# A change to a kernel

A Trainium2 kernel in Tile. Each change is traced through the code before it is run; then its result is given, and at the end why.

## The inputs

From the reference program:

~~~python
D_MODEL = 1024
BATCH = 1
SEQ = 256
DEPTH = 2
ATT_HEADS = 8
ATT_HEAD_DIM = 64
ATT_WIDTH = ATT_HEADS * ATT_HEAD_DIM
IDX_HEADS = 4
IDX_DIM = 64
TOPK_MAX = 256
Q_BLOCK = 128
M_HEADS = 4
M_HEAD_DIM = 128
M_WIDTH = M_HEADS * M_HEAD_DIM
CHUNK = 128
CONV_K = 4
D_FF = 2816
ROPE_THETA = 10000.0
EPS = 1e-6
IN_SIZES = (ATT_WIDTH, ATT_HEAD_DIM, ATT_HEAD_DIM, IDX_HEADS * IDX_DIM, IDX_DIM, IDX_HEADS, 2 * M_WIDTH, M_WIDTH, M_WIDTH, M_HEADS, M_HEADS)
IN_COLS = ATT_WIDTH + 2 * ATT_HEAD_DIM + IDX_HEADS * IDX_DIM + IDX_DIM + IDX_HEADS + 4 * M_WIDTH + 2 * M_HEADS
HEAD_DIM = 64
BLOCK_Q = 128
NEG_INF = -1e30
NORM_EPS = 1e-6
DA_HEADS = 4
DA_QK = DA_HEADS * 2 * HEAD_DIM
DA_V = DA_HEADS * 2 * HEAD_DIM
GRID_W = 64
NA_HEADS = 4
NA_WIDTH = NA_HEADS * HEAD_DIM
NA_WIN_ROWS = 8
NA_WIN_COLS = 16
DIL_CONFIGS = ((128, 1), (512, 4), (2048, 16))
DIL_GROUPS = 3
DIL_HEADS = 4
DIL_WIDTH = DIL_GROUPS * DIL_HEADS * HEAD_DIM
DIL_OUT = DIL_HEADS * HEAD_DIM
def setup_inputs(seed=0):
    out = dict(first_inputs(seed))
    for name, value in second_inputs(seed + 1).items():
        if name != "x":
            out[name + "_2"] = value
    return out
def setup_inputs(seed=0):
    import zlib
    import numpy as np
    out = dict(_drawn_inputs(seed))
    spreads = {}
    factors = {'conv_b': 3.434,
     'q_norm': 4.907,
     'k_norm': 5.29,
     'm_norm': 2.984,
     'ffn2_norm': 2.941,
     'mix_norm_g_2': 8.0,
     'ffn_norm_g_2': 4.126,
     'da_lambda_2': 5.318,
     'da_subln_g_2': 8.0,
     'na_rpb_2': 8.0,
     'router_group_b_2': 8.0,
     'router_expert_b_2': 6.783,
     'final_norm_g_2': 2.836}
    for name, (base, spread) in spreads.items():
        noise = np.random.default_rng([zlib.crc32(name.encode()), seed]).standard_normal(out[name].shape)
        drawn = base * np.exp(spread * noise) if base else spread * noise
        out[name] = jnp.asarray(drawn.astype(out[name].dtype))
    for name, factor in factors.items():
        out[name] = (out[name] * factor).astype(out[name].dtype)
    return out
~~~

## The kernel

This version passes the check below. Parts that the changes do not touch are left out, as marked.

~~~python
# ... lines 1 to 5 stand in the diff
from concourse import mybir
F32 = mybir.dt.float32
F32R = mybir.dt.float32r
AF = mybir.ActivationFunctionType
ALU = mybir.AluOpType
S = 256
D = 1024
KT = 8
DFF = 2816
EPS = 1e-6
RING = 5
SPL = 4
BIG = 7
LA = 2
ADA_STEPS = 2 * KT + 4
# ... lines 21 to 68 left out
    return bass.AP(tensor=t.tensor, offset=t.offset + off, ap=[list(d) for d in dims])
class Ctx:
    pass
def setup(es, tc, aps):
# ... lines 73 to 75 left out
    es.enter_context(tc.manual_schedule())
    c.const = es.enter_context(tc.tile_pool(name="const", bufs=1))
    c.ring = es.enter_context(tc.tile_pool(name="ring", bufs=RING))
# ... lines 79 to 96 stand in the diff
    cv = lambda n: t[:, CO[n][1]:CO[n][1] + CO[n][2]]
    if i == 0:
        c.ident = cv("ident")
# ... lines 100 to 113 left out
def mm(c, out, lhsT, rhs, start, stop):
    c.nc.tensor.matmul(out, lhsT, rhs, start=start, stop=stop, skip_group_check=True)
class WStream:
    def __init__(self, c, items):
        self.c, self.items = c, items
        self.ready, self.loaded, self.pos = [], [], 0
        self.then, self.end = None, len(items)
# ... lines 121 to 132 left out
    def fill(self, n):
        nc = self.c.nc
        while len([r for r in self.ready if type(r) is tuple]) < n and (self.loaded or self.pos < self.end):
            if not self.loaded:
                self.load()
            raw, a, b, step = self.loaded.pop(0)
            if not step:
                self.ready.append(raw)
                continue
            for r in range(0, a, step):
                o, e = r * b, step * b
                pair = self.c.spl.tile([128, 2048], F32R, name="pair")
                hi, lo = pair[:, 0:1024], pair[:, 1024:2048]
                nc.scalar.copy(hi[:, :e], raw[:, o:o + e])
                nc.vector.tensor_sub(lo[:, :e], raw[:, o:o + e], hi[:, :e])
                self.ready.append((hi, lo))
    def get(self):
        self.fill(LA + 1)
        return self.ready.pop(next(i for i, r in enumerate(self.ready) if type(r) is tuple))
    def get_raw(self):
        n = LA + 1
        while all(type(r) is tuple for r in self.ready):
            self.fill(n)
            n += 1
        return self.ready.pop(next(i for i, r in enumerate(self.ready) if type(r) is not tuple))
class Side:
    def __init__(self):
        self.tasks = []
    def add(self, g):
        self.tasks.append(g)
        return g
    def tick(self, n=1):
        for _ in range(n):
# ... lines 166 to 171 left out
        while self.tasks if g is None else g in self.tasks:
            self.tick()
def pipe(units, width=2):
    units, active, free = list(units), [], True
# ... lines 176 to 188 left out
def sum_squares(c, eng, ssum, sqs):
    nc = c.nc
    for b in range(4):
        sq = ssum if b == 0 else sqs[b % len(sqs)]
        nc.scalar.square(sq, c.x[:, 2 * b:2 * b + 2])
# ... lines 194 to 218 stand in the diff
    nc.scalar.copy(r, p[:, :S])
    return rc, r
def ffn_items(wg, wu, wd, extra=()):
# ... lines 222 to 225 left out
    for p in range(np_):
        out += [gu(wg, p), gu(wu, p)]
        if p:
            out.append(dn(p - 1))
    out.append(dn(np_ - 1))
    n, total = ADA_STEPS * (len(extra) // KT), 2 * len(out) - 3
    for r in reversed(range(len(extra))):
        step = (r // KT) * ADA_STEPS + 2 * (r % KT)
# ... lines 234 to 245 stand in the diff
        count = 0
        def tick():
            nonlocal count
            total = 6 * NP - 3
            for _ in range(min(n_extra, n_extra * (count + 1) // total) - min(n_extra, n_extra * count // total)):
                next(extra, None)
            count += 1
# ... lines 253 to 259 stand in the diff
                    for kk in range(4):
                        k = half * 4 + kk
                        for f in range(2):
                            o = t[:, f * 256:(f + 1) * 256]
                            w = slice(kk * 256 + f * 128, kk * 256 + f * 128 + 128)
                            mm(c, o, hi[:, w], c.xh[:, k], k == 0 and f == 0, False)
                            mm(c, o, hi[:, w], c.xl[:, k], False, False)
# ... lines 267 to 273 stand in the diff
            nc.vector.tensor_mul(v(gt), v(gp), rb)
            nc.scalar.activation(gt, gt, AF.Silu)
            ut = pool.tile([128, 512], F32, name="ut", bufs=1)
            nc.vector.tensor_mul(v(ut), v(up), rb)
            nc.vector.tensor_mul(ut, ut, gt)
            hh = pool.tile([128, 512], F32R, name="hh")
            hl = pool.tile([128, 512], F32R, name="hl")
            nc.scalar.copy(hh, ut)
            nc.vector.tensor_sub(hl, ut, hh)
            hs[p] = (hh, hl)
        def down(p):
            hh, hl = hs.pop(p)
            for f in range(2):
                hi, lo = ws.get()
                sl = slice(f * 256, f * 256 + 256)
                for m in range(8):
                    o = acc[m // 2][:, (m % 2) * 256:(m % 2) * 256 + 256]
# ... lines 291 to 314 stand in the diff
P1 = dict(gate_b=(0, 8), qn=(8, 64), qns=(72, 64), kn=(136, 64), kns=(200, 64), m_norm=(264, 512),
          conv_w=(776, 32), conv_b=(808, 8))
P1W = 816
def mixer1_items(w, wif, wout):
    out = []
    rows = lambda h: slice(h * 512, h * 512 + 512)
# ... lines 321 to 331 left out
def proj_tok(c, ws, ncols, tick, done=None):
    ps = [c.bank("wk") for _ in range(2)]
    for j in range(4):
        hi, lo = ws.get()
# ... lines 336 to 348 left out
def proj_feat(c, ws, tick, done=None):
    p = c.bank("wk")
    per, nk, xh, xl = 4, KT, c.xh, c.xl
    for j in range(2):
        hi, lo = ws.get()
        for kk in range(per):
            k = j * per + kk
            for f in range(2):
# ... lines 357 to 360 left out
                mm(c, o, lo[:, w], xh[:, k], False, k == nk - 1)
        if j and done:
            done(p)
        tick()
    return p
def pe_t(c, out, in_):
    n = in_.shape[0]
    c.nc.tensor.transpose(out, in_, c.ident[:n, :n])
# ... lines 369 to 393 stand in the diff
        tI = T([128, 4, S], "tI")
        qT = T([128, 4, S], "qT")
# ... lines 396 to 398 left out
        def index():
            z = tb[:, :, 128:448].rearrange("p t (h d) -> p t h d", d=64)
            ra = T4((2, 5, 64)).rearrange("p (t h d) -> p t h d", t=2, h=5)
# ... lines 402 to 540 left out
        hs = T([128, 2, 4], "hs")
        att = T([128, 4, S], "att")
# ... lines 543 to 619 left out
        at = side.add(attention())
# ... lines 621 to 682 left out
        def mlstm_out(t):
# ... lines 684 to 710 left out
            for h in range(4):
                o = hn[:, t, h * 128:h * 128 + 128]
                nc.scalar.activation(o, nus[h // 2][:, h % 2, 0:128], AF.Copy, scale=den[:, h:h + 1])
                junk = T([128, 128], "e0", 4)
                nc.scalar.activation(junk, nus[h // 2][:, h % 2, 0:128], AF.Square, scale=den[:, h:h + 1],
                                     accum_out=hs[:, t, h:h + 1])
# ... lines 717 to 746 left out
        acc = [pa() for _ in range(4)]
        side.add(pipe([mlstm_out(0), mlstm_out(1)]))
        for h in range(2):
            for n in range(2):
                for j in range(2):
                    hi, lo = ws.get()
                    for kk in range(2):
                        k = h * 4 + j * 2 + kk
                        for m in range(4):
                            o = acc[n * 2 + m // 2][:, (m % 2) * 256:(m % 2) * 256 + 256]
                            w = slice(kk * 512 + m * 128, kk * 512 + m * 128 + 128)
                            mm(c, o, hi[:, w], yh[:, k], k == 0 and m % 2 == 0, False)
                            mm(c, o, hi[:, w], yl[:, k], False, False)
# ... lines 760 to 768 stand in the diff
    return [([(w[k * 128:k * 128 + 128, None, cb * 2048:cb * 2048 + 2048], 0, 1, 0, 2048)], 1, 2048, 0)
            for cb in cbs for k in range(KT)]
def silu_c(c, pool, cc):
    nc = c.nc
    cs = pool.tile([128, 8], F32, name="cs", bufs=1)
    nc.scalar.activation(cs, cc, AF.Tanh, scale=0.5)
# ... lines 775 to 824 left out
    for mp in range(4):
# ... lines 826 to 828 left out
def mixer2_items(w, pa_, pn, pd, wout):
# ... lines 830 to 834 left out
    G = 4608
# ... lines 836 to 838 left out
    dn = lambda mp: ([(rr(wout[mp * 256:mp * 256 + 256, :]), 0, 2, 0, 1024)], 2, 1024, 1)
    gates = lambda mp: [feat(G + (mp * 3 + b) * 256) for b in range(3)]
    out += gates(0) + gates(1)
    for mp in range(4):
        out.append(proj(mp))
        if mp + 2 < 4:
            out += gates(mp + 2)
# ... lines 846 to 882 stand in the diff
            nc.vector.scalar_tensor_tensor(c.xl[:, k - 1], hs.pop(k - 1), shift[:, k - 1:k], c.xh[:, k - 1],
                                           op0=ALU.add, op1=ALU.subtract)
def split(c, hi, lo, src):
    c.nc.scalar.copy(hi, src)
    c.nc.vector.tensor_sub(lo, src, hi)
def mixer2_consts(c, pool, l, par, mod, lam_init):
    nc = c.nc
    T = lambda shape, name: pool.tile(shape, F32, name=f"{name}{l}", bufs=1)
    P = lambda n: par[:, P2[n][0]:P2[n][0] + P2[n][1]]
    G = T([128, 8], "G")
# ... lines 893 to 897 left out
    nc.vector.tensor_reduce(ls, lp, axis=mybir.AxisListType.X, op=ALU.add)
    nc.scalar.activation(ls, ls, AF.Exp)
    lam = T([128, 1], "lam")
    nc.vector.scalar_tensor_tensor(lam, ls[:, 0:1], lam_init, ls[:, 1:2], op0=ALU.add, op1=ALU.subtract)
# ... lines 902 to 908 stand in the diff
    pw = lambda: c.bank("wk")
# ... lines 910 to 916 stand in the diff
        oh[n] = keep.tile([128, k, S], F32R, name="oh" + n)
        ol[n] = keep.tile([128, k, S], F32R, name="ol" + n)
    gts = {}
    def gate_items(mp):
        for b in range(3):
            g = gts[mp, b] = keep.tile([128, 512], F32, name="gate", bufs=6)
            proj_feat(c, ws, tick, lambda p: nc.scalar.activation(g, p, AF.Tanh, scale=0.5))
# ... lines 924 to 930 stand in the diff
                r = T([128, 2, S], "rot", 10)
                u = T([128, 2, S], "nm", 3)
                ps = bass.AP(tensor=p.tensor, offset=p.offset + S, ap=[list(p.ap[0]), [-S, 2], [1, S]])
                nc.vector.scalar_tensor_tensor(r, p, scale, c.cosf[:, None, :].to_broadcast([128, 2, S]),
                                               op0=ALU.mult, op1=ALU.mult)
                nc.vector.scalar_tensor_tensor(u, ps, scale, c.sinf, op0=ALU.mult, op1=ALU.mult)
                nc.vector.tensor_add(r, r, u)
                have[name] = r
            proj_feat(c, ws, tick, done)
        def values(name):
            def done(ps):
                v = T([128, 2, 512], name[0:1] + "v", 1 if name == "av" else 2)
                nc.scalar.copy(v[:, 0], ps[0])
                nc.vector.tensor_copy(v[:, 1], ps[1])
                have[name] = v
            proj_tok(c, ws, 512, tick, done)
        def plain(name, scale):
            def done(p):
                r = T([128, 2, S], "rot", 10)
                nc.scalar.activation(r.rearrange("p a s -> p (a s)"), p, AF.Copy, scale=scale)
                have[name] = r
# ... lines 952 to 956 left out
        def diff(g):
            yield from wait(("q", g), ("k", g))
# ... lines 959 to 976 left out
            for m in range(4):
                e.append(T([128, 2, S], "e", 6))
                for t in range(2):
                    nc.scalar.activation(e[m][:, t], lg[m][:, t * 256:t * 256 + 256], AF.Exp, bias=mx[:, m, t:t + 1],
                                         accum_out=sm[:, m, t:t + 1])
                if m == 1:
                    yield
            yield from wait("av")
# ... lines 985 to 1029 left out
        def dilated(t):
            yield from wait(*[(n, g) for n in "qk" for g in range(2, 5)])
# ... lines 1032 to 1053 left out
            yield from wait("v0", "v1")
# ... lines 1055 to 1084 left out
        def neigh(j):
            yield from wait("qn", "kn")
# ... lines 1087 to 1101 left out
            for i in range(2):
                e.append(T([128, 2, S], "e", 6))
                for t in range(2):
                    nc.vector.tensor_tensor_reduce(e[i][:, t], lg[i][:, t * 256:t * 256 + 256], nab[2 * j + i][:, t], -1.0, 3.0e38,
                                                   ALU.add, ALU.min, mx[:, i, t:t + 1])
                    nc.scalar.activation(e[i][:, t], e[i][:, t], AF.Exp, scale=-1.0, bias=mx[:, i, t:t + 1],
                                         accum_out=sm[:, i, t:t + 1])
# ... lines 1109 to 1133 left out
        at = side.add(pipe([diff(0), diff(1), dilated(0), dilated(1), neigh(0), neigh(1)]))
# ... lines 1135 to 1148 left out
    acc = [pa() for _ in range(4)]
    def merge(mp):
        ps = [px(), px(), pw()]
        ks = [("a", k, 0) for k in range(4)] + [("n", k, 1) for k in range(2)] + [("d", k, 2) for k in range(2)]
        for half in range(2):
            hi, lo = ws.get()
            for kk in range(4):
                n, k, b = ks[half * 4 + kk]
                last = k == (3 if n == "a" else 1)
# ... lines 1158 to 1168 left out
        mh = keep.tile([128, 512], F32R, name="mh", bufs=2)
        ml = keep.tile([128, 512], F32R, name="ml", bufs=2)
        nc.scalar.activation(mh, m[0], AF.Copy, scale=0.5)
        nc.vector.scalar_tensor_tensor(ml, m[0], 0.5, mh, op0=ALU.mult, op1=ALU.subtract)
        return mh, ml
    def down(mp, mh, ml):
        for f in range(2):
            hi, lo = ws.get()
            sl = slice(f * 256, f * 256 + 256)
            for m in range(8):
                o = acc[m // 2][:, (m % 2) * 256:(m % 2) * 256 + 256]
# ... lines 1180 to 1186 stand in the diff
        if mp + 2 < 4:
            gate_items(mp + 2)
# ... lines 1189 to 1198 stand in the diff
    pos = np.arange(S)
    r, cl = pos // 64, pos % 64
    lo = np.clip(cl - 8, 0, 48)
    dr = r[None, :] - r[:, None] + 7
    dc = cl[None, :] - cl[:, None] + 15
    ok = (cl[None, :] >= lo[:, None]) & (cl[None, :] < lo[:, None] + 16)
# ... lines 1205 to 1208 left out
NE = 32
# ... lines 1210 to 1212 left out
class ExpertSlots:
    def __init__(self, c, w1, w3, w2, big):
        self.c = c
        self.w = (w1, w3, w2)
        seq = [("u", 0, i) for i in range(4)]
        for e in range(1, NE):
            seq += [("u", e, i) for i in range(4)] + [("d", e - 1, i) for i in range(2)]
        self.seq = seq + [("d", NE - 1, i) for i in range(2)]
        b = [big] * BIG
        turn = [c.ring] * RING + [c.spl] * SPL + b
        n, rest = divmod(len(self.seq) - BIG, len(turn))
        self.pools = b + turn * n + ([c.spl] * SPL + b)[:rest]
        self.slots = len(turn)
        self.tiles, self.pos, self.used = {}, 0, 0
    def fetch(self, kind, e, i, t):
        nc = self.c.nc
        w1, w3, w2 = self.w
# ... lines 1230 to 1246 left out
    def get(self, kind, e, i):
        t = self.tiles.pop((kind, e, i))
        return t
    def done(self, n=1):
        self.used += n
        self.pump()
def expert_up(c, p, x, slots):
    for k in range(KT):
        v = slots(k // 2).rearrange("p (k a c) -> p k a c", k=2, a=2)
        for h in range(2):
            mm(c, p[64 * h:64 * h + 64, :].rearrange("p (a c) -> p a c", a=2), x[:, k],
               v[:, k % 2, :, 256 * h:256 * h + 256], k == 0, k == KT - 1)
def expert_act(c, pool, p):
    s = pool.tile([128, 256], F32, name="sg", bufs=2)
    c.nc.scalar.activation(s, p[:, 0:256], AF.Silu)
    h = pool.tile([128, 256], F32, name="hm", bufs=2)
# ... lines 1263 to 1276 stand in the diff
            mm(c, p[64 * f:64 * f + 64, :], ht[:, r % 2, 64 * (r // 2):64 * (r // 2) + 64],
               v[:, r % 2, 512 * f:512 * f + 512], r == 0, r == 3)
# ... lines 1279 to 1281 left out
def scatter(c, acc, y, st, first, last):
    for f in range(4):
        for h in range(2):
            k = 4 * h + f
            r = slice(64 * h, 64 * h + 64)
# ... lines 1287 to 1293 stand in the diff
        pe_t(c, p[:, t * 128:t * 128 + 128], w)
    st = pool.tile([128, S], F32, name="st", bufs=3)
    c.nc.scalar.copy(st, p[:, 0:S])
    return st
def affine(c, on_act, out, in_, scale, shift):
    if on_act:
        c.nc.scalar.activation(out, in_, AF.Identity, scale=scale, bias=shift)
    else:
        c.nc.vector.tensor_scalar(out, in_, scale, shift, op0=ALU.mult, op1=ALU.add)
def router_weights(c, pool, par, mod, wr, rcol, G):
# ... lines 1304 to 1328 stand in the diff
    for b in range(2):
        for t in range(2):
            nc.scalar.activation(hh[:, t, b * 512:b * 512 + 512], pt[2 * t + b], AF.Copy, scale=rc[:, t:t + 1])
    def onehot(v, n, name):
        m = T([128, 2], name + "m")
        V.tensor_reduce(m, v, axis=X, op=ALU.max)
        mb = m[:, :, None].to_broadcast([128, 2, n])
        e = T([128, 2, n], name + "e")
        V.tensor_tensor(e, v, mb, op=ALU.is_equal)
        V.scalar_tensor_tensor(e, e, -64.0, c.iota[:, None, 0:n].to_broadcast([128, 2, n]), op0=ALU.mult, op1=ALU.add)
        f = T([128, 2], name + "f")
        V.tensor_reduce(f, e, axis=X, op=ALU.min)
# ... lines 1341 to 1351 left out
    V.tensor_reduce(le, l48.rearrange("p t g e -> p t e g"), axis=X, op=ALU.add)
    o1, m1 = onehot(le, 8, "a")
    V.scalar_tensor_tensor(le, o1, NEG, le, op0=ALU.mult, op1=ALU.add)
    o2, m2 = onehot(le, 8, "b")
    oh = [T([128, 2, 4, 8], "oh0"), T([128, 2, 4, 8], "oh1")]
    for o, e in zip(oh, (o1, o2)):
        V.tensor_mul(o, ogb, e[:, :, None, :].to_broadcast([128, 2, 4, 8]))
# ... lines 1359 to 1365 stand in the diff
    mm(c, p[:, 32:64], one, ohs[:, 0], False, True)
    mm(c, p[:, 64:96], one, ohs[:, 0], True, False)
    mm(c, p[:, 64:96], one, ohs[:, 1], False, True)
    for b in range(2):
        for t in range(2):
            o = slice(b * 512, b * 512 + 512)
            V.scalar_tensor_tensor(hl[:, t, o], pt[2 * t + b], rc[:, t:t + 1], hh[:, t, o], op0=ALU.mult, op1=ALU.subtract)
    pos = T([128, 2, 32], "pos")
# ... lines 1374 to 1377 left out
    mosti = T([128, 1], "mosti", dt=I32)
# ... lines 1379 to 1407 left out
    V.tensor_reduce(pg, eg, axis=X, op=ALU.add)
    w1 = T([128, 2], "w1")
    V.scalar_tensor_tensor(w1, d, 1.0, pg, op0=ALU.add, op1=ALU.mult)
    V.reciprocal(w1, w1)
    w2 = T([128, 2], "w2")
    V.tensor_mul(w2, d, w1)
    wm = T([128, 2, 32], "wm")
# ... lines 1415 to 1417 left out
    acc = [c.bank("acc") for _ in range(4)]
    xe = {0: T([128, KT, 256], "xe", 2)}
    for _ in gather(gt, 256, xe[0]):
# ... lines 1421 to 1423 left out
    for e in range(NE + 2):
        if e < NE:
# ... lines 1426 to 1430 left out
            up = pw()
            expert_up(c, up, xe[e // 4][:, :, (e % 4) * CAP:(e % 4 + 1) * CAP], lambda i: tiles[i])
            es_.done(4)
            if e == NE - 1:
                more()
            hms[e] = expert_act(c, pool, up)
            sts[e] = weighted(c, pool, lambda t: pos[:, t, e:e + 1], lambda t: wm[:, t, e:e + 1])
            next(nxt, None)
        if 1 <= e <= NE:
            ht = expert_t(c, pool, hms.pop(e - 1))
        if e >= 2:
            scatter(c, acc, ys.pop(e - 2), sts.pop(e - 2), e == 2, e == NE + 1)
        if 1 <= e <= NE:
            dt_ = [es_.get("d", e - 1, i) for i in range(2)]
            ys[e - 1] = expert_down(c, pool, ht, lambda i: dt_[i])
# ... lines 1446 to 1456 stand in the diff
    n = nc.values_load(mosti[0:1, 0:1], min_val=0, max_val=S)
    with tc.If(n > CAP):
        with tc.For_i(0, NE, 1) as e:
            tiles = [big.tile([128, 2048], F32, name="raw") for _ in range(6)]
            for i in range(4):
                v = tiles[i].rearrange("p (k a c) -> p k a c", k=2, a=2)
                for a, w in enumerate((w1, w3)):
                    nc.sync.dma_start(v[:, :, a], w[bass.ds(e, 1), i * 256:i * 256 + 256].rearrange("o (k p) c -> p (o k) c", p=128))
            for i in range(2):
                nc.sync.dma_start(tiles[4 + i].rearrange("p (k c) -> p k c", k=2),
                                  w2[bass.ds(e, 1), i * 256:i * 256 + 256].rearrange("o (k p) c -> p (o k) c", p=128))
# ... lines 1468 to 1474 stand in the diff
                    nc.vector.tensor_scalar(g, c.iota[:, 0:CAP], pr[:, t:t + 1], None, op0=ALU.is_equal)
                    gt.append(g)
                for k in range(KT):
                    o = p[:, k * CAP:(k + 1) * CAP]
                    for t in range(2):
                        mm(c, o, hh[:, t, k * 128:k * 128 + 128], gt[t], k == 0 and t == 0, False)
                        mm(c, o, hl[:, t, k * 128:k * 128 + 128], gt[t], False, t == 1)
# ... lines 1482 to 1497 stand in the diff
                nc.vector.tensor_copy(a[:, :, 0:31], tmp[:, :, 0:31])
PG = dict(ffn1=0, mix=16, ffn2=32, final=48, c=56)
def program(tc, a):
    nc = tc.nc
    with ExitStack() as es:
        c = setup(es, tc, a)
        K = c.const
        fs = es.enter_context(ExitStack())
        pool = fs.enter_context(tc.tile_pool(name="first", bufs=1, side="right", reuse_waits="tile"))
        c.x = pool.tile([128, KT, S], F32, name="x0")
# ... lines 1508 to 1511 left out
        gain = lambda n, l=0: g[:, PG[n] + 8 * l:PG[n] + 8 * l + 8]
        par2 = [K.tile([128, P2W], F32, name=f"par2_{l}") for l in range(2)]
        mod = [K.tile([128, 48], F32, name=f"mod{l}") for l in range(2)]
        items = []
        cbs = [[(0, 0), (0, 1)], [(0, 2)], [(1, 0), (1, 1)], [(1, 2)]]
# ... lines 1517 to 1525 left out
        ws = WStream(c, items)
        ws.end = ends[0]
        par1 = [pool.tile([128, P1W], F32, name="par1", bufs=1)]
        load_consts(c, 1, pool)
        for l in range(2):
            nc.gpsimd.dma_start(par2[l], a["par2"][l])
        cs = silu_c(c, pool, gain("c"))
# ... lines 1533 to 1554 stand in the diff
            with ExitStack() as le:
                st = {}
                def open_slots():
                    big = le.enter_context(tc.tile_pool(name="big", bufs=BIG, side="right", reuse_waits="tile"))
# ... lines 1559 to 1582 stand in the diff
    rows = lambda t: np.broadcast_to(t.reshape(1, -1), (128, t.size))
    cols = lambda t: t.reshape(-1, 128).T
    halves = lambda t: np.concatenate([t[32:], t[:32]])
    o = {}
    o["x"] = c_(v["x"][0].T.reshape(KT, 128, S).transpose(1, 0, 2))
# ... lines 1588 to 1627 left out
~~~

## The check

Each version is built for the chip and then run in the instruction-level simulator with its race detector on. The run must end, and the outputs must be finite and agree with the reference within bounds. A version can fail by a data race, a semaphore race, a deadlock, NaN or inf, wrong values, a read of memory that it has not written, or a refusal by the build. The simulator fills memory that was never written with NaN and refuses most reads of bytes that still belong to an earlier tile. Tile gives a tile its slot at its first write; tiles of one tag take their slots in the order in which the code first writes them, while other ready work may be reordered; a deadlock over slots is found when the kernel is built.

## Change 1, to the kernel above

~~~diff
--- before.py
+++ after.py
@@ -1,5 +1,5 @@
 import math
-from contextlib import ExitStack, contextmanager
+from contextlib import ExitStack
 import numpy as np
 import concourse.bass as bass
 import concourse.tile as tile
@@ -79,18 +79,23 @@
     c.spl = es.enter_context(tc.tile_pool(name="spl", bufs=SPL))
     c.xh = c.const.tile([128, KT, S], F32R, name="xh")
     c.xl = c.const.tile([128, KT, S], F32R, name="xl")
+    ps = es.enter_context(tc.tile_pool(name="ps", bufs=1, space=bass.MemoryType.PSUM, reuse_waits="tile"))
+    c.bank = lambda tag="wk": ps.tile([128, 512], F32, name=tag, bufs=4 if tag == "acc" else 2)
+    turn = iter(())
+    def either():
+        nonlocal turn
+        t = next(turn, None)
+        if t is None:
+            turn = iter(("ax",))
+            t = "wk"
+        return c.bank(t)
+    c.either = either
     load_consts(c, 0, c.const)
     c.ones = c.const.tile([128, 1], F32, name="ones")
     nc.vector.memset(c.ones, 1.0)
     c.nhalf = c.const.tile([128, 32], F32, name="nhalf")
     nc.gpsimd.memset(c.nhalf, -0.5)
     return c
-@contextmanager
-def banks(c, wk=4, acc=4, ax=0):
-    with c.tc.tile_pool(name="ps", bufs=1, space=bass.MemoryType.PSUM, reuse_waits="tile") as pool:
-        n = dict(wk=wk, acc=acc, ax=ax)
-        c.bank = lambda tag="wk": pool.tile([128, 512], F32, name=tag, bufs=n[tag])
-        yield
 def load_consts(c, i, pool):
     t = pool.tile([128, CW[i]], F32, name=f"cst{i}")
     c.nc.gpsimd.dma_start(t, c.a[f"cst{i}"])
@@ -194,25 +199,25 @@
         if b:
             eng.tensor_add(ssum, ssum, sq)
     return ssum
-def prep_norm(c, g, ssum, sqs):
+class Scaled:
+    def __init__(self, c, g):
+        self.c, self.g = c, g
+    def done(self, k):
+        c, g = self.c, self.g[:, k:k + 1]
+        c.nc.scalar.activation(c.xh[:, k], c.x[:, k], AF.Copy, scale=g)
+        c.nc.vector.scalar_tensor_tensor(c.xl[:, k], c.x[:, k], g, c.xh[:, k], op0=ALU.mult, op1=ALU.subtract)
+    def pe(self):
+        pass
+def finish_norm(c, pool, ssum, tags):
     nc = c.nc
-    for k in range(KT):
-        nc.scalar.activation(c.xh[:, k], c.x[:, k], AF.Copy, scale=g[:, k:k + 1])
-        nc.vector.scalar_tensor_tensor(c.xl[:, k], c.x[:, k], g[:, k:k + 1], c.xh[:, k],
-                                       op0=ALU.mult, op1=ALU.subtract)
-    return sum_squares(c, nc.gpsimd, ssum, sqs)
-def finish_norm(c, pool, ssum, row=True):
-    nc = c.nc
-    p = c.bank("wk")
+    p = c.bank(tags[0])
     for t in range(2):
         for i in range(2):
             mm(c, p[:, t:t + 1], ssum[:, i, t * 128:t * 128 + 128], c.ones[:, 0:1], i == 0, i == 1)
     rc = pool.tile([128, 2], F32, name="rc", bufs=1)
     nc.vector.tensor_scalar(rc, p[:, 0:2], 1.0 / D, EPS, op0=ALU.mult, op1=ALU.add)
     nc.gpsimd.tensor_tensor(rc, rc, c.nhalf[:, 0:2], op=ALU.pow)
-    if not row:
-        return rc, None
-    p = c.bank("wk")
+    p = c.bank(tags[1])
     for t in range(2):
         mm(c, p[:, t * 128:t * 128 + 128], rc[:, t:t + 1].to_broadcast([128, 128]), c.ident, True, True)
     r = pool.tile([128, S], F32, name="rstd", bufs=1)
@@ -234,12 +239,12 @@
         piece = -(-(step + 1) * total // n) - 1
         out.insert(piece // 2, extra[r])
     return out
-def ffn(c, ws, g, extra=None, n_extra=0, xo=None):
+def ffn(c, ws, pre, extra=None, n_extra=0, xo=None):
     nc, tc = c.nc, c.tc
     NP = DFF // 256
-    with banks(c, wk=3, ax=1), tc.tile_pool(name="ffn", bufs=2, reuse_waits="tile") as pool:
+    with tc.tile_pool(name="ffn", bufs=2, reuse_waits="tile") as pool:
         c.ada_tmp = (pool.tile([128, 2048], F32, name="adapart", bufs=1), pool.tile([128, 512], F32, name="adarow", bufs=1))
-        ssum = prep_norm(c, g, pool.tile([128, 2, S], F32, name="ssum", bufs=1), [pool.tile([128, 2, S], F32, name="sq") for _ in range(2)])
+        ssum = sum_squares(c, nc.gpsimd, pool.tile([128, 2, S], F32, name="ssum", bufs=1), [pool.tile([128, 2, S], F32, name="sq") for _ in range(2)])
         rstd = None
         acc = [c.bank("acc") for _ in range(4)]
         hs = {}
@@ -253,7 +258,7 @@
         def gu(p):
             nonlocal rstd
             gp = c.bank("wk")
-            up = c.bank("wk")
+            up = c.bank("ax")
             for t in (gp, up):
                 for half in range(2):
                     hi, lo = ws.get()
@@ -267,7 +272,7 @@
                             mm(c, o, lo[:, w], c.xh[:, k], False, k == 7)
                     tick()
             if p == 0:
-                rstd = finish_norm(c, pool, ssum)[1]
+                rstd = finish_norm(c, pool, ssum, ("wk", "ax"))[1]
             rb = rstd[:, None, :].to_broadcast([128, 2, S])
             v = lambda t: t.rearrange("p (f s) -> p f s", f=2)
             gt = pool.tile([128, 512], F32, name="gt", bufs=1)
@@ -291,24 +296,37 @@
                     w = slice(m * 128, m * 128 + 128)
                     mm(c, o, hi[:, w], hh[:, sl], p == 0 and f == 0 and m % 2 == 0, False)
                     mm(c, o, hi[:, w], hl[:, sl], False, False)
-                    mm(c, o, lo[:, w], hh[:, sl], False, p == NP - 1 and f == 1)
+                    mm(c, o, lo[:, w], hh[:, sl], False, False)
                 tick()
+        def last():
+            hh, hl = hs.pop(NP - 1)
+            w2 = [ws.get() for _ in range(2)]
+            for b in range(4):
+                for m in (2 * b, 2 * b + 1):
+                    o = acc[b][:, (m % 2) * 256:(m % 2) * 256 + 256]
+                    w = slice(m * 128, m * 128 + 128)
+                    for f, (hi, lo) in enumerate(w2):
+                        sl = slice(f * 256, f * 256 + 256)
+                        mm(c, o, hi[:, w], hh[:, sl], False, False)
+                        mm(c, o, hi[:, w], hl[:, sl], False, False)
+                        mm(c, o, lo[:, w], hh[:, sl], False, f == 1)
+                pre.pe()
+                for k in (2 * b, 2 * b + 1):
+                    a = acc[b][:, (k % 2) * 256:(k % 2) * 256 + 256]
+                    if xo is None:
+                        nc.vector.scalar_tensor_tensor(c.x[:, k], a, 0.5, c.x[:, k], op0=ALU.mult, op1=ALU.add)
+                    else:
+                        v = lambda t: t.rearrange("p (j c) -> p j c", c=4)
+                        nc.vector.scalar_tensor_tensor(xo[:, k].rearrange("p (c j) -> p j c", c=4), v(a), 0.5, v(x0[:, k]),
+                                                       op0=ALU.mult, op1=ALU.add)
+                    pre.done(k)
+            pre.pe()
         for p in range(NP):
             gu(p)
             if p:
                 down(p - 1)
-        down(NP - 1)
-        for b in range(4):
-            xv = c.x[:, 2 * b:2 * b + 2].rearrange("p k s -> p (k s)")
-            if xo is None:
-                nc.vector.scalar_tensor_tensor(xv, acc[b], 0.5, xv, op0=ALU.mult, op1=ALU.add)
-                continue
-            v = lambda t: t.rearrange("p (k j c) -> p k j c", k=2, c=4)
-            for k in range(2):
-                nc.vector.scalar_tensor_tensor(xo[:, 2 * b + k].rearrange("p (c j) -> p j c", c=4), v(acc[b])[:, k], 0.5,
-                                               v(xv)[:, k], op0=ALU.mult, op1=ALU.add)
-    if xo is not None:
-        c.x = xo
+        x0, c.x = c.x, xo or c.x
+        last()
 NEG = -3.0e38
 GONE = -3.4028e38
 FAR = -1.0e30
@@ -369,25 +387,25 @@
 def swapped(t, dims_before, off=0):
     return bass.AP(tensor=t.tensor, offset=t.offset + off + 32,
                    ap=[list(t.ap[0])] + [list(d) for d in dims_before] + [[-32, 2], [1, 32]])
-def mixer1(c, ws, g, par):
+def mixer1(c, ws, pre, par):
     nc, tc = c.nc, c.tc
     side = Side()
-    pw = lambda: c.bank("wk")
+    pw = c.either
     pa = lambda: c.bank("acc")
-    with banks(c), tc.tile_pool(name="mix1", bufs=1, reuse_waits="tile") as pool:
+    with tc.tile_pool(name="mix1", bufs=1, reuse_waits="tile") as pool:
         T = lambda shape, name, bufs=1, dt=F32: pool.tile(shape, dt, name=name, bufs=bufs)
         def T4(shape, rest=None):
             t = pool.tile([128, 1024], F32, name="s4", bufs=3)
             n = int(np.prod(shape))
             return t[:, :n]
         P = lambda n: par[:, P1[n][0]:P1[n][0] + P1[n][1]]
-        ssum = prep_norm(c, g, T([128, 4, S], "att")[:, 0:2], [T4((2, S)).rearrange("p (a s) -> p a s", a=2) for _ in range(2)])
+        ssum = sum_squares(c, nc.gpsimd, T([128, 4, S], "att")[:, 0:2], [T4((2, S)).rearrange("p (a s) -> p a s", a=2) for _ in range(2)])
         tab = T([128, 2, 2, 2, 64], "tab")
         for i, (a, b) in enumerate((("qn", "qns"), ("kn", "kns"))):
             nc.gpsimd.tensor_mul(tab[:, i, 0], c.cos2, P(a)[:, None, :].to_broadcast([128, 2, 64]))
             nc.gpsimd.tensor_mul(tab[:, i, 1], c.sin2, P(b)[:, None, :].to_broadcast([128, 2, 64]))
         psb = proj_tok(c, ws, 460, side.tick)
-        rc, rstd = finish_norm(c, pool, ssum)
+        rc, rstd = finish_norm(c, pool, ssum, ("ax", "ax"))
         tb = T([128, 2, 460], "tb")
         for t in range(2):
             nc.scalar.activation(tb[:, t], psb[t][:, :460], AF.Copy, scale=rc[:, t:t + 1])
@@ -760,9 +778,10 @@
                             mm(c, o, lo[:, w], yh[:, k], False, k == 7)
                     side.tick(2)
             side.drain()
-        for b in range(4):
-            xv = c.x[:, 2 * b:2 * b + 2].rearrange("p k s -> p (k s)")
-            nc.vector.tensor_add(xv, acc[b], xv)
+        for k in range(KT):
+            nc.vector.tensor_add(c.x[:, k], acc[k // 2][:, (k % 2) * 256:(k % 2) * 256 + 256], c.x[:, k])
+            pre.done(k)
+        pre.pe()
 P2 = dict(mix_g=(0, 8), ffn_g=(8, 8), ada_b=(16, 48), subln=(64, 128), lam=(192, 256), rb=(448, 36), c=(484, 8))
 P2W = 492
 def ada_items(w, cbs):
@@ -846,37 +865,49 @@
         if mp:
             out.append(dn(mp - 1))
     return out + [dn(3)]
-def token_sums(c, pool, junk, extra=None):
-    nc = c.nc
-    pt = [c.bank("acc") for _ in range(4)]
-    ss = pool.tile([128, 2, 3], F32, name="ss", bufs=1)
-    for k in range(KT):
-        for t in range(2):
-            pe_t(c, pt[2 * t + k // 4][:, (k % 4) * 128:(k % 4) * 128 + 128], c.x[:, k, t * 128:t * 128 + 128])
-        if extra:
-            extra(k)
-        if k in (3, 5, 7):
-            n, o = (512, 0) if k == 3 else (256, (k - 5) * 128)
-            for t in range(2):
-                nc.scalar.activation(junk()[:, 0:n], pt[2 * t + k // 4][:, o:o + n], AF.Square,
-                                     accum_out=ss[:, t, (k - 3) // 2:(k - 1) // 2])
-    rc = pool.tile([128, 2], F32, name="rc", bufs=1)
-    nc.vector.tensor_reduce(rc, ss, axis=mybir.AxisListType.X, op=ALU.add)
-    nc.vector.tensor_scalar(rc, rc, 1.0 / D, EPS, op0=ALU.mult, op1=ALU.add)
-    nc.gpsimd.tensor_tensor(rc, rc, c.nhalf[:, 0:2], op=ALU.pow)
-    return rc, pt
+class Sums:
+    def __init__(self, c, pool, extra=None):
+        self.c, self.extra = c, extra
+        self.ss = pool.tile([128, 2, 3], F32, name="ss", bufs=1)
+        self.rc = pool.tile([128, 2], F32, name="rc", bufs=1)
+        self.ready, self.seen, self.pt = [], set(), None
+    def done(self, k):
+        self.ready.append(k)
+    def pe(self):
+        c, nc = self.c, self.c.nc
+        if self.ready and not self.pt:
+            self.pt = [c.bank(n) for n in ("ax", "ax", "wk", "wk")]
+        for k in self.ready:
+            for t in range(2):
+                pe_t(c, self.pt[2 * t + k // 4][:, (k % 4) * 128:(k % 4) * 128 + 128], c.x[:, k, t * 128:t * 128 + 128])
+            if self.extra:
+                self.extra(k)
+            self.seen.add(k)
+            for i, (a, n) in enumerate(((0, 4), (4, 2), (6, 2))):
+                if k in range(a, a + n) and self.seen >= set(range(a, a + n)):
+                    junk = c.xl.rearrange("p k s -> p (k s)")
+                    for t in range(2):
+                        nc.scalar.activation(junk[:, 0:n * 128], self.pt[2 * t + a // 4][:, (a % 4) * 128:(a % 4 + n) * 128],
+                                             AF.Square, accum_out=self.ss[:, t, i:i + 1])
+        self.ready = []
+    def rstd(self):
+        nc, rc = self.c.nc, self.rc
+        nc.vector.tensor_reduce(rc, self.ss, axis=mybir.AxisListType.X, op=ALU.add)
+        nc.vector.tensor_scalar(rc, rc, 1.0 / D, EPS, op0=ALU.mult, op1=ALU.add)
+        nc.gpsimd.tensor_tensor(rc, rc, self.c.nhalf[:, 0:2], op=ALU.pow)
+        return rc
 def token_row(c, rc):
-    p = c.bank("wk")
+    p = c.bank("acc")
     for t in range(2):
         mm(c, p[:, t * 128:t * 128 + 128], rc[:, t:t + 1].to_broadcast([128, 128]), c.ident, True, True)
     return p[:, 0:S]
-def norm_mod(c, pool, tmp, G, shift):
+def norm_mod(c, sums, tmp, G, shift):
     nc = c.nc
-    rrow = token_row(c, token_sums(c, pool, lambda: tmp(512))[0])
+    rrow = token_row(c, sums.rstd())
     hs = {}
     for k in range(KT + 1):
         if k < KT:
-            hs[k] = tmp(S)
+            hs[k] = tmp()
             nc.vector.scalar_tensor_tensor(hs[k], c.x[:, k], G[:, k:k + 1], rrow, op0=ALU.mult, op1=ALU.mult)
             nc.scalar.activation(c.xh[:, k], hs[k], AF.Identity, bias=shift[:, k:k + 1])
         if k:
@@ -902,7 +933,7 @@
     gs = P("subln")
     nc.vector.tensor_scalar(gs, gs, 1.0 - lam_init, None, op0=ALU.mult)
     return G, lam, gs
-def mixer2(c, ws, mod, bias_ap, consts, after_att, prepare):
+def mixer2(c, ws, sums, pre, mod, bias_ap, consts, after_att, prepare):
     nc, tc = c.nc, c.tc
     side = Side()
     tick = side.tick
@@ -910,7 +941,6 @@
     pa = lambda: c.bank("acc")
     px = lambda: c.bank("ax")
     es = ExitStack()
-    es.enter_context(banks(c, wk=2, ax=2))
     keep = es.enter_context(tc.tile_pool(name="m2k", bufs=1, reuse_waits="tile"))
     oh, ol = {}, {}
     for n, k in (("a", 4), ("n", 2), ("d", 2)):
@@ -924,7 +954,7 @@
     with tc.tile_pool(name="m2a", bufs=1, reuse_waits="tile") as pool:
         T = lambda shape, name, bufs=1, dt=F32: pool.tile(shape, dt, name=name, bufs=bufs)
         G, lam, gs = consts
-        norm_mod(c, pool, lambda n: T([128, 512], "e", 6)[:, 0:n], G, mod[:, 0:8])
+        norm_mod(c, sums, lambda: T([128, 512], "e", 6)[:, 0:S], G, mod[:, 0:8])
         def rot(name, scale):
             def done(p):
                 p = p.rearrange("p (a s) -> p a s", a=2)
@@ -1180,7 +1210,24 @@
                 w = slice(m * 128, m * 128 + 128)
                 mm(c, o, hi[:, w], mh[:, sl], mp == 0 and f == 0 and m % 2 == 0, False)
                 mm(c, o, hi[:, w], ml[:, sl], False, False)
-                mm(c, o, lo[:, w], mh[:, sl], False, mp == 3 and f == 1)
+                mm(c, o, lo[:, w], mh[:, sl], False, False)
+    def last(mh, ml):
+        w2 = [ws.get() for _ in range(2)]
+        for b in range(4):
+            for m in (2 * b, 2 * b + 1):
+                o = acc[b][:, (m % 2) * 256:(m % 2) * 256 + 256]
+                w = slice(m * 128, m * 128 + 128)
+                for f, (hi, lo) in enumerate(w2):
+                    sl = slice(f * 256, f * 256 + 256)
+                    mm(c, o, hi[:, w], mh[:, sl], False, False)
+                    mm(c, o, hi[:, w], ml[:, sl], False, False)
+                    mm(c, o, lo[:, w], mh[:, sl], False, f == 1)
+            pre.pe()
+            for k in (2 * b, 2 * b + 1):
+                nc.vector.scalar_tensor_tensor(c.x[:, k], acc[b][:, (k % 2) * 256:(k % 2) * 256 + 256], mod[:, 16 + k:17 + k],
+                                               c.x[:, k], op0=ALU.mult, op1=ALU.add)
+                pre.done(k)
+        pre.pe()
     prev = None
     for mp in range(4):
         cur = merge(mp)
@@ -1189,10 +1236,7 @@
         if mp:
             down(mp - 1, *prev)
         prev = cur
-    down(3, *prev)
-    for m in range(8):
-        nc.vector.scalar_tensor_tensor(c.x[:, m], acc[m // 2][:, (m % 2) * 256:(m % 2) * 256 + 256], mod[:, 16 + m:17 + m],
-                                       c.x[:, m], op0=ALU.mult, op1=ALU.add)
+    last(*prev)
     es.close()
 def na_bias(rpb):
     H = rpb.shape[0]
@@ -1263,14 +1307,14 @@
     c.nc.vector.tensor_mul(h, s, p[:, 256:512])
     return h
 def expert_t(c, pool, h):
-    p = c.bank("wk")
+    p = c.either()
     for b in range(2):
         pe_t(c, p[:, b * 128:b * 128 + 128], h[:, b * 128:b * 128 + 128])
     t = pool.tile([128, 2, 128], F32, name="ht", bufs=2)
     c.nc.scalar.copy(t, p[:, 0:256].rearrange("p (b s) -> p b s", b=2))
     return t
 def expert_down(c, pool, ht, slots):
-    p = c.bank("wk")
+    p = c.either()
     for r in range(4):
         v = slots(r // 2).rearrange("p (k c) -> p k c", k=2)
         for f in range(2):
@@ -1287,7 +1331,7 @@
             mm(c, acc[k // 2][:, (k % 2) * 256:(k % 2) * 256 + 256], y[r, f * 128:f * 128 + 128], st[r, :],
                first and f % 2 == 0, last)
 def weighted(c, pool, posf, wf):
-    p = c.bank("wk")
+    p = c.either()
     for t in range(2):
         w = pool.tile([128, 128], F32, name="gw", bufs=2)
         c.nc.vector.tensor_scalar(w, c.iota, posf(t), wf(t), op0=ALU.is_equal, op1=ALU.mult)
@@ -1304,25 +1348,33 @@
     nc = c.nc
     P = lambda n: par[:, P2[n][0]:P2[n][0] + P2[n][1]]
     nc.vector.scalar_tensor_tensor(G, mod[:, 32:40], 1.0, P("ffn_g"), op0=ALU.add, op1=ALU.mult)
-    p = c.bank("wk")
+    p = c.either()
     for k in range(KT):
         mm(c, p[:, 0:36], mod[:, 24 + k:25 + k].to_broadcast([128, 128]), wr[:, k], k == 0, k == KT - 1)
     nc.vector.tensor_add(rcol, p[:, 0:36], P("rb"))
     nc.vector.tensor_mul(wr, wr, G[:, :, None].to_broadcast([128, KT, 36]))
-def moe(c, pool, es_, mod, wr, rcol, G, more, ahead):
+class Routed(Sums):
+    def __init__(self, c, pool, wr):
+        super().__init__(c, pool, self.route)
+        self.wr, self.logits, self.n = wr, None, 0
+    def route(self, k):
+        c = self.c
+        if self.logits is None:
+            self.logits = c.bank("acc")
+        for t in range(2):
+            mm(c, self.logits[:, t * 36:t * 36 + 36], c.x[:, k, t * 128:t * 128 + 128], self.wr[:, k],
+               self.n == 0 and t == 0, self.n == KT - 1)
+        self.n += 1
+def moe(c, pool, es_, sums, pre, mod, rcol, G, more, ahead, over):
     nc, tc = c.nc, c.tc
-    pw = lambda: c.bank("wk")
+    pw = c.either
     T = lambda shape, name, bufs=1, dt=F32: pool.tile(shape, dt, name=name, bufs=bufs)
     X = mybir.AxisListType.X
     V = nc.vector
     shift = mod[:, 24:32]
     hh = c.xh.rearrange("p k s -> p (k s)").rearrange("p (t d) -> p t d", t=2)
     hl = c.xl.rearrange("p k s -> p (k s)").rearrange("p (t d) -> p t d", t=2)
-    pl = pw()
-    def column(k):
-        for t in range(2):
-            mm(c, pl[:, t * 36:t * 36 + 36], c.x[:, k, t * 128:t * 128 + 128], wr[:, k], k == 0 and t == 0, k == KT - 1)
-    rc, pt = token_sums(c, pool, lambda: T([128, 512], "y", 3), column)
+    rc, pt, pl = sums.rstd(), sums.pt, sums.logits
     L = T([128, 2, 36], "L")
     for t in range(2):
         V.scalar_tensor_tensor(L[:, t], pl[:, t * 36:t * 36 + 36], rc[:, t:t + 1], rcol, op0=ALU.mult, op1=ALU.add)
@@ -1359,7 +1411,7 @@
     ohs = T([128, 2, 32], "ohs")
     f32 = lambda t: t.rearrange("p t g e -> p t (g e)")
     V.tensor_add(ohs, f32(oh[0]), f32(oh[1]))
-    p = pw()
+    p = c.bank("acc")
     one = c.ones.to_broadcast([128, 128])
     mm(c, p[:, 0:32], c.below, ohs[:, 0], True, True)
     mm(c, p[:, 32:64], c.below, ohs[:, 1], True, False)
@@ -1446,11 +1498,13 @@
             es_.done(2)
             if e == NE:
                 ahead()
-    for m in range(8):
-        V.scalar_tensor_tensor(c.x[:, m], acc[m // 2][:, (m % 2) * 256:(m % 2) * 256 + 256], mod[:, 40 + m:41 + m],
-                               c.x[:, m], op0=ALU.mult, op1=ALU.add)
-    return mosti, pos, wm
-def overflow(c, pool, big, w1, w3, w2, mosti, pos, wm, mod, G):
+    over(acc, mosti, pos, wm)
+    for k in (0, 4, 1, 5, 2, 6, 3, 7):
+        V.scalar_tensor_tensor(c.x[:, k], acc[k // 2][:, (k % 2) * 256:(k % 2) * 256 + 256], mod[:, 40 + k:41 + k],
+                               c.x[:, k], op0=ALU.mult, op1=ALU.add)
+        pre.done(k)
+    pre.pe()
+def overflow(c, pool, big, w1, w3, w2, acc, mosti, pos, wm, mod, G):
     nc, tc = c.nc, c.tc
     hh = c.xh.rearrange("p k s -> p (k s)").rearrange("p (t d) -> p t d", t=2)
     hl = c.xl.rearrange("p k s -> p (k s)").rearrange("p (t d) -> p t d", t=2)
@@ -1468,7 +1522,7 @@
             for r in range(1, S // CAP):
                 pr = pool.tile([128, 2], F32, name="pr", bufs=2)
                 nc.vector.tensor_scalar(pr, pos[:, :, 0], -float(CAP * r), None, op0=ALU.add)
-                p = c.bank("wk")
+                p = c.either()
                 gt = []
                 for t in range(2):
                     g = pool.tile([128, 4, CAP], F32R, name="Gt", bufs=4)[:, 0]
@@ -1482,16 +1536,12 @@
                 xe = pool.tile([128, KT, 256], F32, name="xe", bufs=2)[:, :, 0:CAP]
                 for k in range(KT):
                     affine(c, k % 2, xe[:, k], p[:, k * CAP:(k + 1) * CAP], G[:, k:k + 1], mod[:, 24 + k:25 + k])
-                up = c.bank("wk")
+                up = c.either()
                 expert_up(c, up, xe, lambda i: tiles[i])
                 ht = expert_t(c, pool, expert_act(c, pool, up))
                 y = expert_down(c, pool, ht, lambda i: tiles[4 + i])
                 st = weighted(c, pool, lambda t: pr[:, t:t + 1], lambda t: wm[:, t, 0:1])
-                acc = [c.bank("acc") for _ in range(4)]
-                scatter(c, acc, y, st, True, True)
-                for m in range(8):
-                    nc.vector.scalar_tensor_tensor(c.x[:, m], acc[m // 2][:, (m % 2) * 256:(m % 2) * 256 + 256],
-                                                   mod[:, 40 + m:41 + m], c.x[:, m], op0=ALU.mult, op1=ALU.add)
+                scatter(c, acc, y, st, False, True)
             for a in (pos, wm):
                 tmp = pool.tile([128, 2, 32], F32, name="shift", bufs=2)
                 nc.vector.tensor_copy(tmp[:, :, 0:31], a[:, :, 1:32])
@@ -1533,22 +1583,27 @@
         def ada_steps(j):
             for l, cb in cbs[j]:
                 yield from ada(c, ws, cs, *c.ada_tmp, [cb], par2[l], mod[l])
+        pre = Scaled(c, gain("ffn1"))
+        for k in range(KT):
+            pre.done(k)
         for l in range(2):
             if l:
                 par1 = [pool.tile([128, P1W], F32, name="par1", bufs=1)]
             nc.gpsimd.dma_start(par1[0], a["par1"][l])
-            ffn(c, ws, gain("ffn1", l), ada_steps(2 * l), ADA_STEPS * len(cbs[2 * l]))
-            mixer1(c, ws, gain("mix", l), par1[0])
+            ffn(c, ws, Scaled(c, gain("mix", l)), ada_steps(2 * l), ADA_STEPS * len(cbs[2 * l]))
+            mixer1(c, ws, Scaled(c, gain("ffn2", l)), par1[0])
+            pre, xo = Scaled(c, gain("ffn1", 1)), None
             if l:
                 second = es.enter_context(tc.tile_pool(name="second", bufs=1, reuse_waits="tile"))
-                x2 = second.tile([128, KT, S], F32, name="x2")
+                xo = second.tile([128, KT, S], F32, name="x2")
                 load_consts(c, 2, second)
                 wr = second.tile([128, 2, KT, 36], F32, name="wr")
                 nc.gpsimd.dma_start(wr, a["w_router"])
                 rg = [second.tile([128, KT], F32, name=f"rg{i}") for i in range(2)]
                 rcol = [second.tile([128, 36], F32, name=f"rcol{i}") for i in range(2)]
                 m2c = [mixer2_consts(c, second, i, par2[i], mod[i], 0.8 - 0.6 * math.exp(-0.3 * i)) for i in range(2)]
-            ffn(c, ws, gain("ffn2", l), ada_steps(2 * l + 1), ADA_STEPS * len(cbs[2 * l + 1]), x2 if l else None)
+                pre = Sums(c, second)
+            ffn(c, ws, pre, ada_steps(2 * l + 1), ADA_STEPS * len(cbs[2 * l + 1]), xo)
         fs.close()
         for l in range(2):
             w1, w3, w2 = (a[n][l] for n in ("expert_w1_2", "expert_w3_2", "expert_w2_2"))
@@ -1559,24 +1614,25 @@
                     st["big"] = big
                     st["ex"] = ExpertSlots(c, w1, w3, w2, big)
                     ws.then = st["ex"].one
-                mixer2(c, ws, mod[l], a["na_bias"][l], m2c[l], open_slots,
+                routed = Routed(c, second, wr[:, l])
+                mixer2(c, ws, pre, routed, mod[l], a["na_bias"][l], m2c[l], open_slots,
                        lambda: router_weights(c, second, par2[l], mod[l], wr[:, l], rcol[l], rg[l]))
                 ws.then = None
                 st["ex"].pump()
-                with banks(c), tc.tile_pool(name="moe", bufs=1, reuse_waits="tile") as pool:
+                with tc.tile_pool(name="moe", bufs=1, reuse_waits="tile") as pool:
                     def more():
                         ws.end = ends[-1]
                         ws.load(RING)
-                    r = moe(c, pool, st["ex"], mod[l], wr[:, l], rcol[l], rg[l], more, lambda: ws.fill(LA + 1))
-                    overflow(c, pool, st["big"], w1, w3, w2, *r, mod[l], rg[l])
-        with banks(c), tc.tile_pool(name="last", bufs=2, reuse_waits="tile") as pool:
-            sq = [pool.tile([128, 2, S], F32, name="sq", bufs=3) for _ in range(3)]
-            rc, rstd = finish_norm(c, pool, sum_squares(c, nc.vector, sq[0], sq[1:]))
+                    pre = Sums(c, second)
+                    moe(c, pool, st["ex"], routed, pre, mod[l], rcol[l], rg[l], more, lambda: ws.fill(LA + 1),
+                        lambda *r: overflow(c, pool, st["big"], w1, w3, w2, *r, mod[l], rg[l]))
+        with tc.tile_pool(name="last", bufs=2, reuse_waits="tile") as pool:
+            rrow = token_row(c, pre.rstd())
             for b in range(4):
                 y = pool.tile([128, 2, S], F32, name="yo")
                 for i in range(2):
                     k = 2 * b + i
-                    nc.vector.scalar_tensor_tensor(y[:, i], c.x[:, k], gain("final")[:, k:k + 1], rstd, op0=ALU.mult, op1=ALU.mult)
+                    nc.vector.scalar_tensor_tensor(y[:, i], c.x[:, k], gain("final")[:, k:k + 1], rrow, op0=ALU.mult, op1=ALU.mult)
                 nc.sync.dma_start(a["out"][:, 2 * b:2 * b + 2], y)
 def lay_out(v):
     c_ = np.ascontiguousarray
~~~

### Trace

1. Hunks in order.
- `setup`: one PSUM pool "ps" for the whole program, tags acc 4, wk 2, ax 2, and a helper `c.either`; `banks` goes.
- `Scaled` replaces `prep_norm`; `finish_norm` takes tags.
- `ffn`: `up` on ax, new `last()`, x update per k.
- `mixer1`: `pw = c.either`, per-k residual.
- `Sums` replaces `token_sums`; junk goes to `c.xl`; `token_row` uses acc.
- `mixer2`: gets `sums`, `pre`, and its own `last`.
- Expert helpers use `c.either`; `Routed` forms logits in an acc bank.
- `moe`: calls `over` before the residual; `overflow` scatters into the live acc.
- `program`: wiring, final norm through `pre.rstd()`.

2. Bank count. A [128,512] F32 tile is 2048 bytes per partition, one bank. 4 + 2 + 2 = 8, and the Trainium skill gives 8 banks per partition. It fits exactly.

3. `c.either`. First call: `next(turn, None)` is None, so the tag is "wk" and turn becomes ("ax",). Second: "ax". Third: "wk". Strict alternation, with state kept across phases.

4. `ffn` ticks. `last()` has no `tick()`; do the extras still finish? `gu` ticks 4 times for 11 values of p, 44; `down` runs for p = 0..9, 2 each, 20; the sum is 64. `total = 6 * NP - 3` is 63, and at count 62 the step reaches `n_extra`. All extras are issued before `last()`.

5. `last()` holds two weight pairs. First `get`: `fill(3)`, pop, 2 ready and 1 held. Second: fill to 3 ready with 1 held, 4 pairs, SPL = 4; pop. No fifth pair is requested until the matmuls on both held pairs are written. This holds for `ffn` and for `mixer2`. The expert tiles are fetched by `pump` after `mixer2` returns, or by `then` in unseen lines of the loader.

6. Accumulation in `last()`. The start flag was given at p == 0, f == 0, m even, on each bank; odd m finds clear bits and overwrites. In `last()` all matmuls use False, so they add. For bank b both m values end before the DVE reads `acc[b]`, while the next matmuls go to another bank. In `mixer2` the same loop uses mp == 0 as start. Correct.

7. `x0, c.x = c.x, xo or c.x` stands before `last()`, whose closure reads `x0`. With `xo` set, `v(x0[:, k])` is [128,64,4], the output view is "p (c j) -> p j c", also [128,64,4], and `pre.done` only appends. With `xo` None, `Scaled.done` reads the updated `c.x[:, k]`. The one PSUM input per VectorE instruction is respected: `a` in PSUM, the other operand in SBUF.

8. Gains. The initial `Scaled(gain("ffn1"))` fills `xh`, `xl` for k = 0..7. First `ffn` writes mix l, `mixer1` writes ffn2 l, the l = 0 second `ffn` writes ffn1 of layer 1 (columns 8..15). At l = 1 the last is replaced by `Sums`. Every norm's `xh`, `xl` has a writer before its projections. The earlier readers of `xh` and `xl` (`gu`, the projections) are all written before, and tracked.

9. `ffn` banks at p = 0: gp wk, up ax, then `finish_norm` takes the second wk and the second ax while both are unread. Two of each, just enough, provided ada holds no ax then. After 4 ticks at most 40·4//63 = 2 of its steps have been issued. Ada's bank lines are left out; before, it had to live with at most one ax if it used that tag. Later, `up` of p is read before `up` of p + 1 is written, so one ax remains.

10. `Sums` in `ffn`. b = 0: `pe` with empty ready does nothing. b = 1: ready [0,1], pt takes ax, ax, wk, wk; gp and up of p = 10 have been read. Transposes put k = 0 at columns 0..127 of pt[0], pt[2]. Group (0,4) closes at k = 3, (4,2) at 5, (6,2) after the final `pe`. All three columns of `ss` are written. Junk goes to `c.xl`, whose readers are over; `norm_mod` rewrites it.

11. In `moe` the order is 0,4,1,5,2,6,3,7 in one `pe`: (4,2) closes at 5, (0,4) at 3, (6,2) at 7, each once. `pe` follows all residuals; `hl`, which is `c.xl`, has no later reader.

12. `Routed` asks for an acc bank while mixer2's four acc tiles are live: deadlock? `route` first writes during `pe` in b = 1, after the VectorE reads of `acc[0]` for k = 0, 1 were written. That slot is released by earlier instructions, so the wait is met. Flags: start only for n == 0, t == 0; t = 1 lies in other columns with cleared bits. `wr` is scaled by `prepare`, called in unseen lines; no call stands in the final mp loop or in `last`, so it comes earlier.

13. `moe` entry: pt holds all four wk and ax banks until `hl` is computed. Does anything ask for wk or ax meanwhile? The one-hot matmuls use `p = c.bank("acc")`, and pl holds another acc; four exist and mixer2's are read out. The visible code up to `hl` takes none. Closed by that tag change.

14. "ss" and "rc" have bufs=1 in `second`. `Routed` is constructed before mixer2 reads `pre`, but its first write comes in `last`, after `norm_mod`. The next `Sums` writes at the end of `moe`, after `rc` served `hl`. Slots go at first write, so no stale read.

15. `overflow`. `lambda *r` passes (acc, mosti, pos, wm), matching the signature. `scatter(..., False, True)` adds onto banks whose bits were set at e == 2; the stop flag has no effect on the chip per the Trainium skill's PSUM page. Each r takes p, up, expert_t, expert_down, weighted, read at once. The residual afterwards multiplies the sum by `mod` once, algebraically as before.

16. `mixer1`. `psb` holds both wk, `finish_norm` takes ax, ax: fits. Afterwards `pw` alternates, while `proj_tok` takes both wk and `proj_feat` one. Can a side task ask for a wk while a projection holds both, or can alternate calls put two long-lived banks on one tag? Four wk were interchangeable before. The attention and mLSTM lines holding banks across yields are left out; the visible `nus` pair takes one of each tag if its two calls are adjacent. Nothing printed shows a clash, and this cannot be closed from the page.

17. Tail. `token_row` takes an acc bank after moe's acc tiles are read; `rrow` is the only PSUM input of the final product. `norm_mod` likewise, before mixer2's later acc allocations.

18. Weighing. No printed line gives a certain fault. The riskiest printed access is the logits bank over live acc tiles, closed by the reads of `acc[0]` before `pre.pe()` in b = 1. The open risk is a slot deadlock in mixer1 through `c.either`. The forecast is a pass, with deadlock as the main alternative.

Verdict before the run: it passes the check (chance of passing: 66 in 100).

### Result

The version passed the check.

## Why change 1 passed

A near version deadlocked:

~~~text
DeadlockException: Deadlock detected!
Tile y_17023 (needed by I-16911, BassTileConditionalBlock from kernel.py::1513) is waiting for a slot of tag 'y' (without tag= or offset=, a tile's tag is its name) of pool 'moe' (bufs=3); only 1 of that tag's slots is held (by y_16883), but this control-flow block can't start until as many are free as its body uses.
If the tiles on a line above must be live at the same time, raise bufs= for their tag or give some of them another tag.
  line 1680, in kernel: with tile.TileContext(nc) as tc:
~~~

From that version to this one:

~~~diff
--- before.py
+++ after.py
@@ -1491,6 +1491,4 @@
         if 1 <= e <= NE:
             ht = expert_t(c, pool, hms.pop(e - 1))
-        if e == NE + 1:
-            over(acc, mosti, pos, wm)
         if e >= 2:
             scatter(c, acc, ys.pop(e - 2), sts.pop(e - 2), e == 2, e == NE + 1)
@@ -1501,4 +1499,5 @@
             if e == NE:
                 ahead()
+    over(acc, mosti, pos, wm)
     for k in (0, 4, 1, 5, 2, 6, 3, 7):
         V.scalar_tensor_tensor(c.x[:, k], acc[k // 2][:, (k % 2) * 256:(k % 2) * 256 + 256], mod[:, 40 + k:41 + k],
@@ -1543,5 +1542,5 @@
                 y = expert_down(c, pool, ht, lambda i: tiles[4 + i])
                 st = weighted(c, pool, lambda t: pr[:, t:t + 1], lambda t: wm[:, t, 0:1])
-                scatter(c, acc, y, st, False, False)
+                scatter(c, acc, y, st, False, True)
             for a in (pos, wm):
                 tmp = pool.tile([128, 2, 32], F32, name="shift", bufs=2)
~~~

The easiest place to break is `over(acc, mosti, pos, wm)`, now called before the residual, while the expert sums still stand in the accumulators it adds to. `overflow` is a `tc.If` block holding a `tc.For_i`, and the message states the rule: the block cannot start until as many slots are free as its body uses.

Its body calls `expert_down` once per `r in range(1, S // CAP)`. Eight CAP-wide slices of a 512-column bank fit CAP = 64 (its definition is left out), so three `y` tiles, equal to the `bufs=3` reported.

In the near version `over` stood inside the loop at `e == NE + 1`, before `scatter(c, acc, ys.pop(e - 2), ...)`. The last expert's `y` (likely `y_16883`) was then unread. Its reader stood after the block, and the block waited for that slot: the reported cycle, with one slot held.

In this version the call follows the loop. The last `scatter` has already read the last `y`, so all three slots can be freed first. The same order frees the last `st`.

The block still precedes the residual, so `acc` is complete before `c.x` takes it. Adding to it with `first` False works because TensorE's written bits stay set; by the Trainium skill's PSUM page `last_mm` changes nothing. The near version's False there is not its fault.

On a chip. No chip run of this version is shown, and a pass in the simulator leaves that open.

The trace in hindsight. The forecast was right, but step 15 reached it without the deciding check. It tested the arguments, the accumulation flags and the single multiplication by `mod`, and said of the banks "read at once"; it never counted the `y` slots the conditional block needs free, nor asked whether the last `scatter` precedes it. Step 5 counts `fill` wrongly: it appends every pair of a raw tile at once, two for a tile like the printed `dn` (`2, 1024, 1`), so from two ready the first `get` makes four and the second adds none, and not three and then three; its limit of four pairs still stands. The recounts hold: 64 ticks against 63, 40·4//63 = 2, four pairs for SPL = 4, eight banks. The result settles the open doubts of steps 9 and 16 for the build and the simulator: ada's banks and mixer1's use of `c.either` cause no slot deadlock. Both rested on left-out lines, as did the placing of the `prepare` call in step 12.

To carry over. When a conditional block is moved next to a loop that shares its pool tags, count the slots its body uses per tag, and check that, where none is to spare, every tile still holding one, other than those the body itself uses (here `acc`), has its last reader before the block.
